# A change to a kernel

A Trainium2 kernel in raw Bass. Each change is traced through the code before it is run; then its result is given, and at the end why.

## The inputs

From the reference program:

~~~python
D_MODEL = 1024
BATCH = 1
SEQ = 256
DEPTH = 2
HEAD_DIM = 64
HGRN_WIDTH = D_MODEL // 4
HGRN_HEADS = HGRN_WIDTH // HEAD_DIM
HGRN_KEY_DIM = HEAD_DIM
HGRN_VAL_DIM = HEAD_DIM
HGRN_KEY_WIDTH = HGRN_HEADS * HGRN_KEY_DIM
HGRN_CHUNK = 64
ATTN_WIDTH = 3 * D_MODEL // 8
ATTN_HEADS = ATTN_WIDTH // HEAD_DIM
DILATED_PAIRS = ((128, 1), (512, 4), (2048, 16))
ATTN_BLOCK = 128
NUM_BUCKETS = 32
MAX_DISTANCE = 2048
SSM_WIDTH = D_MODEL - HGRN_WIDTH - ATTN_WIDTH
SSM_HEADS = SSM_WIDTH // HEAD_DIM
SSM_GROUPS = 2
SSM_STATE = 128
SSM_CONV = 4
SSM_CHUNK = 64
SSM_CONV_CH = SSM_WIDTH + 2 * SSM_GROUPS * SSM_STATE
MIX_WIDTH = HGRN_WIDTH + ATTN_WIDTH + SSM_WIDTH
IN_SIZES = (HGRN_KEY_WIDTH, HGRN_KEY_WIDTH, HGRN_WIDTH, HGRN_WIDTH, ATTN_WIDTH, ATTN_WIDTH, ATTN_WIDTH, SSM_WIDTH, SSM_CONV_CH, SSM_HEADS)
IN_COLS = 2 * HGRN_KEY_WIDTH + 2 * HGRN_WIDTH + 3 * ATTN_WIDTH + SSM_WIDTH + SSM_CONV_CH + SSM_HEADS
PEER_HEADS = 8
PEER_NKEYS = 128
PEER_DKEY = 128
def setup_inputs(seed=0):
    out = dict(first_inputs(seed))
    for name, value in second_inputs(seed + 1).items():
        if name != "x":
            out[name + "_2"] = value
    return out
def setup_inputs(seed=0):
    import zlib
    import numpy as np
    out = dict(_drawn_inputs(seed))
    spreads = {}
    factors = {'hgrn_norm_w': 5.056,
     'q_norm_w': 8.0,
     'k_norm_w': 8.0,
     'rel_bias': 2.783,
     'ssm_d': 4.402,
     'ffn_norm_w': 8.0,
     'ret_gn_2': 8.0,
     'sg_ln_2': 8.0,
     'norm_xa_2': 8.0,
     'norm_mem_2': 8.0,
     'norm_ffn_2': 3.745,
     'final_norm_2': 2.852}
    for name, (base, spread) in spreads.items():
        noise = np.random.default_rng([zlib.crc32(name.encode()), seed]).standard_normal(out[name].shape)
        drawn = base * np.exp(spread * noise) if base else spread * noise
        out[name] = jnp.asarray(drawn.astype(out[name].dtype))
    for name, factor in factors.items():
        out[name] = (out[name] * factor).astype(out[name].dtype)
    return out
~~~

## The kernel

This version passes the check below. Parts that the changes do not touch are left out, as marked.

~~~python
from collections import defaultdict
from contextlib import ExitStack, contextmanager
import numpy as np
import concourse.bass as bass
from concourse import mybir
ALU = mybir.AluOpType
ACT = mybir.ActivationFunctionType
AX = mybir.AxisListType
F32 = mybir.dt.float32
F32R = mybir.dt.float32r
U32 = mybir.dt.uint32
F16 = mybir.dt.float16
I32 = mybir.dt.int32
P = 128
T = 256
# ... lines 16 to 21 stand in the diff
BIG = 3e38
HEAD = 64
HG_HEADS, AT_HEADS, SS_HEADS = 4, 6, 6
HG_W, AT_W, SS_W = HG_HEADS * HEAD, AT_HEADS * HEAD, SS_HEADS * HEAD
# ... lines 26 to 38 left out
GROUP = 8
GROUPS_OF_TOKENS = T // GROUP
# ... lines 41 to 44 left out
STAGES = 4
GATES = T * NKEYS // 2
HELD = BLOCKS // 2
LATE_AT = GATES + 512 * HELD + 16
# ... lines 49 to 57 left out
for _n, _b in enumerate(LEAD_LOADS[4:]):
# ... lines 59 to 63 left out
FIRST_TURN = GATE_SPLIT[-1] + 1
OWN_X = FIRST_TURN + 2
# ... lines 66 to 70 left out
OUT_SLOTS = 3
HELD_SLOTS = 4
# ... lines 73 to 77 left out
HYBRID_BLOCKS = [
    ("w_in", 0, KD, 0, 512), ("w_in", 0, KD, 512, 256), ("w_in", 0, KD, 768, 512), ("w_in", 0, KD, 1280, 512),
    ("w_in", 0, KD, 2560, 512), ("w_in", 0, KD, 3072, 390), ("w_in", 0, KD, 1792, 512), ("w_in", 0, KD, 2304, 256),
    ("w_out", 0, KD, 0, 512), ("w_out", 0, KD, 512, 512),
    ("peer_w_query", 0, KD, 0, 512), ("peer_w_query", 0, KD, 512, 512),
]
MIX_ORDER = [(8, 0), (8, 1), (9, 0), (9, 1), (8, 2), (8, 3), (9, 2), (9, 3)]
FRONT = [(j, n) for j, block in enumerate(HYBRID_BLOCKS[:8]) for n in range(2 if block[4] == 256 else 4)] + MIX_ORDER
# ... lines 86 to 91 left out
def second_chunks():
# ... lines 93 to 97 left out
    for l in range(DEPTH):
# ... lines 99 to 125 left out
        for n in range(D_FF // 256):
            first = len(chunks)
            columns4(("f", n, 0), "w1_2", 256 * n)
            columns4(("f", n, 1), "w3_2", 256 * n)
            if l and n == 0:
                chunks[first + 1], chunks[first + 2] = chunks[first + 2], chunks[first + 1]
# ... lines 132 to 142 left out
AT = {c[0]: g for g, c in enumerate(CHUNKS)}
# ... lines 144 to 147 left out
for _name, _n in [("attn_norm", KD), ("ffn_norm", KD), ("mix_norm", KD), ("q_norm", 1), ("k_norm", 1),
# ... lines 149 to 152 left out
for _name, _n in [("norm_mix", KD), ("norm_xa", KD), ("norm_mem", KD), ("norm_ffn", KD), ("ret_gn", 4),
# ... lines 154 to 163 left out
    def __init__(self, before=None):
        self.known = before
        self.marks, self.per, self.turns, self.semaphores = {}, {}, {}, {}
class Program:
# ... lines 168 to 170 left out
    def count(self, name=None, stream=None):
        counted = stream or self.own_name
        self.counts[counted] += 1
        if name:
            name = self.named(name)
            assert name not in self.steps.marks, name
            self.steps.marks[name] = (counted, [(loop, base[counted]) for loop, _, base in self.path],
                                      self.counts[counted])
        return self.steps.semaphores[counted], 16 if stream else 1
# ... lines 180 to 203 left out
    def value(self, counted, loops, value, back=0):
# ... lines 205 to 211 left out
        for loop, base in loops:
# ... lines 213 to 218 left out
            if back and loop == shared[-1]:
                value -= back * per
# ... lines 221 to 226 left out
    def at(self, name, back=0):
        if self.steps.known is None:
            return self.steps.semaphores["dma_start"], 1
        marks = self.steps.known.marks
        if self.named(name) in marks:
            return self.value(*marks[self.named(name)], back)
        last = [f"{name}@hybrid{DEPTH - 1}"]
        return self.value(*marks[next(k for k in (name, *last) if k in marks)], back)
# ... lines 235 to 237 left out
def constants():
# ... lines 239 to 261 left out
    for n, span in enumerate(MASKED):
        at = 2 * (T + P) + REL + n * P
# ... lines 264 to 267 left out
        at = h * (T + P)
# ... lines 269 to 271 left out
    at = 4 * (T + P)
# ... lines 273 to 278 left out
def build(nc, dram, out, steps):
    ctx = ExitStack()
    with ctx:
        def sb(name, shape, dt=F32):
            return ctx.enter_context(nc.sbuf_tensor(name, shape, dt))
        for name in ("vector", "scalar", "tensor", "pool", *(f"dma_w{n}" for n in range(RAW_SLOTS)), "dma_down0", "dma_down1", "dma_up0",
                     "dma_up1", "dma_start", "dma_const", "dma_params", "dma_bias_out", "dma_bias_in", "dma_out", "dma_spill", "dma_front0", "dma_front1", "dma_back", *(f"dma_late{n}" for n in range(STAGES))):
            steps.semaphores[name] = ctx.enter_context(nc.semaphore(name))
# ... lines 287 to 292 stand in the diff
            pass
        RING = sb("ring", [P, 2, 4096])
# ... lines 295 to 302 stand in the diff
        STAT = sb("stat", [P, 128])
        with nc.sbuf_tensor("one_hot", [P, 3072], F32) as ONE:
            pass
        with nc.sbuf_tensor("hot_keys", [P, 2, 2, GROUP, P], F16) as HOT_KEYS, \
                nc.sbuf_tensor("hot_second0", [P, 2, GROUP, P], F16) as HOT2_EVEN:
            pass
        with nc.sbuf_tensor("out_hi", [P, OUT_SLOTS, D], F32R) as OUT_HI:
            pass
        with ExitStack() as second:
            second.enter_context(nc.sbuf_tensor("before_ya", [P, 3 * 512 + 8], F32))
            YA_HI = second.enter_context(nc.sbuf_tensor("ya_hi", [P, 2, T], F32R))
        GELU = sb("gelu", [P, 2, 512])
        sb("before_coef", [P, 8])
        COEF_HI, COEF_LO = sb("coef_hi", [P, 2, 512], F32R), sb("coef_lo", [P, 2, 512], F32R)
        KEYS = sb("keys", [P, P])
        sb("behind_keys", [P, 8])
        with nc.sbuf_tensor("out_lo", [P, OUT_SLOTS, D], F32R) as OUT_LO:
            pass
        with nc.sbuf_tensor("hot_second1", [P, 2, GROUP, P], F16) as HOT2_ODD:
            pass
        sb("odd_room", [P, 2 * GROUP * P])
        with nc.sbuf_tensor("hk_both", [P, GROUPS_OF_TOKENS, 2, GROUP, 2], F16) as HK_BOTH, \
                nc.sbuf_tensor("gate_parts", [P, GROUPS_OF_TOKENS, 2, GROUP, 2], F16) as PARTS:
            pass
# ... lines 327 to 329 left out
        with nc.sbuf_tensor("arena", [P, LATE_AT + STAGES * GROUP * 64], F32) as ARENA:
            pass
        with ExitStack() as second:
            def over(name, shape, dt=F32R):
                return second.enter_context(nc.sbuf_tensor(name, shape, dt))
            BRANCH_LO = over("branch_lo", [P, KD, T])
            over("before_mem", [P, N_SPAR], F32)
            MT_HI, MT_LO = over("mt_hi", [P, KD, T]), over("mt_lo", [P, KD, T])
            over("before_w", [P, 2 * KD * T + 8], F32)
# ... lines 339 to 344 left out
        with nc.sbuf_tensor("held_lo", [P, HELD, 512], F32R) as HELD_LO:
            pass
        with nc.sbuf_tensor("before_gate_hi", [P, 17 * 512 + 8], F32), nc.sbuf_tensor("gate_hi0", [P, D], F32R) as GATE_HI0, \
                nc.sbuf_tensor("before_lead_x", [P, 8], F32), \
                nc.sbuf_tensor("lead_x_hi", [P, KD, T], F32R) as LEAD_X_HI, nc.sbuf_tensor("lead_x_lo", [P, KD, T], F32R) as LEAD_X_LO, \
                \
                nc.sbuf_tensor("before_first", [P, 8], F32), nc.sbuf_tensor("first_hi", [P, 2, D], F32R) as FIRST_HI:
            pass
        sb("before_down", [P, 8])
        DOWN_HI, DOWN_LO = sb("down_hi", [P, 2, 2 * D], F32R), sb("down_lo", [P, 2, 2 * D], F32R)
        UP_HI, UP_LO = sb("up_hi", [P, 2, 2 * D], F32R), sb("up_lo", [P, 2, 2 * D], F32R)
        with nc.sbuf_tensor("gate_hi1", [P, D], F32R) as GATE_HI1, nc.sbuf_tensor("gate_hi2", [P, D], F32R) as GATE_HI2:
            pass
        sb("before_h_t_hi", [P, 8])
        with nc.sbuf_tensor("held_hi", [P, HELD_SLOTS, 512], F32R) as HELD_HI:
            pass
        HT_HI = sb("h_t_hi", [P, KD, T], F32R)
        NUMBERS = sb("numbers", [P, P], F16)
        PS = ctx.enter_context(nc.psum_tensor("ps", [P, 8, 512], F32))
# ... lines 364 to 369 left out
        mem_next = nc.dram_tensor("mem_next", [P, KD * T], F32, kind="Internal").ap()
# ... lines 371 to 396 left out
        DECAYED = {span: decayed[2 + n] for n, span in enumerate(SPANS)}
# ... lines 398 to 421 left out
        packed, at = [], 0
# ... lines 423 to 431 left out
        (SPAR, _, MT, MK, MV, _, Z3, YA, QKVG, ZG, GT, MER, QKR, QKT2, DM, MEMW), _ = carve(
            after_scr, N_SPAR, KD * T, KD * T, KD * T, TT * D, HI_SLOTS * CHUNK_SIZE + 16, N_Z3, 2 * T, TT * 1536,
            TT * 512, TT * 3 * D, TT * D, TT * 512, 4 * T, 4 * (T + P), DEPTH * KD)
# ... lines 435 to 438 left out
        QX, SX, PTX = QKVG[:, 0:KD * T], GT[:, 0:TT * 4 * T], GT[:, TT * 4 * T:2 * TT * 4 * T]
        ABC, RT, R = DM[:, 0:4 * T], SCR_[:, 2 * T:6 * T], QKR
        MEMX, MV, MER = (split(a, "p (t n) -> p t n", t=TT) for a in (MEMX, MV, MER))
        MT, MK, MEM_NEXT, QX = (split(a, "p (k t) -> p k t", k=KD) for a in (MT, MK, MEM_NEXT, QX))
# ... lines 443 to 460 left out
        def weight_block(sp, blocks, tag, l, j):
# ... lines 462 to 464 left out
            for half in range(2):
                kk = k // 2
                first = half * kk
                view = ring(j, k, w)[:, first:first + kk, :]
                cols = COLUMNS[name]
                ap = bass.AP(tensor=dram[name].tensor, offset=l * (D * cols) + (k0 + first) * P * cols + c0,
# ... lines 471 to 482 left out
        def split_block(sp, l, j, n):
# ... lines 484 to 488 left out
            ap = bass.AP(tensor=dram[name].tensor, offset=l * (D * cols) + k * n * P * cols + c0,
                         ap=[[cols, P], [P * cols, k], [1, w]])
            sp.e.dma_start(front_raw(j, n, RAW), ap).then_inc(*sp.count(f"h{j}c{n}_in", f"dma_w{slot}"))
        def front_high(a, *chunks):
            for j, n in chunks:
# ... lines 494 to 497 left out
                a.e.activation(front_hi(j, n), front_raw(j, n, RAW), ACT.Copy).then_inc(*a.count(f"h{j}c{n}_hi"))
        def front_low(v, *chunks):
            for j, n in chunks:
                v.e.wait_ge(*v.at(f"h{j}c{n}_hi"))
                v.e.tensor_tensor(front_raw(j, n, RAW_LO), front_raw(j, n, RAW), front_hi(j, n).bitcast(F32), ALU.subtract) \
                    .then_inc(*v.count(f"h{j}c{n}_lo"))
        def front_chunk(pe, j, n, tag, x, free=()):
# ... lines 505 to 510 left out
            last = KD // k - 1
            if j in (0, 4, 5, 10, 11):
                for c in range(-(-w // P)):
                    cw = min(P, w - c * P)
                    for kc in range(k):
                        for i, (y, z) in enumerate(((hi, x[0]), (hi, x[1]), (lo, x[0]))):
                            m = pe.e.matmul(PS[0:cw, 2 * (j % 2) + c // 2, (c % 2) * T:(c % 2 + 1) * T],
                                            y[:, kc, c * P:c * P + cw], z[:, k * n + kc, :],
                                            start=n == 0 and c % 2 == 0 and kc == 0 and i == 0,
                                            stop=n == last and kc == k - 1 and i == 2, skip_group_check=True)
            else:
                for t in range(TT):
                    o = slice(t * P, (t + 1) * P)
                    for kc in range(k):
                        for i, (z, y) in enumerate(((x[0], hi), (x[0], lo), (x[1], hi))):
                            m = pe.e.matmul(PS[:, 2 * (j % 2) + t, 0:w], z[:, k * n + kc, o], y[:, kc, :],
                                            start=n == 0 and kc == 0 and i == 0, stop=n == last and kc == k - 1 and i == 2)
# ... lines 528 to 563 left out
        def lead_high(a, b, js=(0, 1)):
            a.e.wait_ge(*a.at(f"down_in{b}"))
            for j in js:
                a.e.wait_ge(*a.at(lead_slot_free(b, j)))
                a.e.activation(lead_slot(b, j), lead_raw(b, j, RAW), ACT.Copy).then_inc(*a.count(f"lead_hi{b}{j}"))
# ... lines 569 to 642 left out
        def enter_high(a, s, half):
            for t in range(TT):
                o = (slice(None), slice(4 * half, 4 * half + 4), slice(t * P, (t + 1) * P))
                a.e.wait_ge(*a.at(f"m{t}{half}@in{s}"))
                a.e.activation(HT_HI[o], HT[o], ACT.Copy).then_inc(*a.count(f"h{t}{half}@in{s}"))
        def enter_low(v, s, t, half):
            o = (slice(None), slice(4 * half, 4 * half + 4), slice(t * P, (t + 1) * P))
            v.e.wait_ge(*v.at(f"h{t}{half}@in{s}"))
            v.e.tensor_tensor(HT_LO[o], HT[o], HT_HI[o].bitcast(F32), ALU.subtract).then_inc(*v.count(f"l{t}{half}@in{s}"))
# ... lines 652 to 752 left out
        def hybrid_scalar(a, l):
# ... lines 754 to 756 left out
            if l == 0:
                a.e.wait_ge(*a.at("bias_mm@in0"))
                a.e.activation(ONE[0:AT_HEADS, 0:REL], PS[0:AT_HEADS, 3, 0:REL], ACT.Copy).then_inc(*a.count("bias_sb@in0"))
# ... lines 760 to 779 left out
            for t in range(TT):
                a.e.activation(HV[:, t, :], PS[:, 2 + t, 0:HG_W], ACT.Copy, scale=STAT[:, 54 + t:55 + t]) \
# ... lines 782 to 793 left out
            if l == 0:
                a.e.wait_ge(*a.at("flip"))
                a.e.activation(BIAS1.rearrange("p (b h) s -> p b (h s)", b=3), PS[:, 4:7, :], ACT.Copy) \
# ... lines 797 to 800 left out
            a.e.activation(CROSS.rearrange("p (i n) -> p i n", i=2), PS[:, 6:8, 0:2 * P], ACT.Copy) \
# ... lines 802 to 805 left out
            a.e.activation(grams[0:CHUNK, :, :, CHUNK:P],
                           PS[0:CHUNK, 4:6, 0:T].rearrange("p i (n t) -> p i n t", t=CHUNK), ACT.Copy) \
# ... lines 808 to 810 left out
            def tokens_out(j):
                _, _, _, c0, w = HYBRID_BLOCKS[j]
                a.e.wait_ge(*a.at(f"h{j}_mm"))
                for t in range(TT):
                    a.e.activation(U[:, t, c0 - 768:c0 - 768 + w], PS[:, 2 * (j % 2) + t, 0:w], ACT.Copy,
# ... lines 816 to 827 left out
            for s in (0, 64):
                a.e.activation(grams[s:s + 32, :, :, s + 32:s + 64],
                               PS[s:s + 32, 6:8, :].rearrange("p i (n t) -> p i n t", t=P)[:, :, :, s + 32:s + 64],
                               ACT.Copy).then_inc(*a.count("merge32" if s else None))
# ... lines 832 to 846 left out
            a.e.activation(HEADS, PS[:, 4, :], ACT.Copy).then_inc(*a.count())
# ... lines 848 to 851 left out
            for c0, c1, w in ((0, 2, STAT[:, 57:58]), (2, 3, STAT[:, 57:58]), (3, 4, hpar("k_norm")), (4, 6, hpar("k_norm"))):
                a.e.activation(QKT[:, c0:c1, :].rearrange("p c t -> p (c t)"),
                               PS[:, 5 + c0 // 2, (c0 % 2) * T:(c0 % 2) * T + (c1 - c0) * T], ACT.Copy, scale=w) \
                    .then_inc(*a.count("qkt" if c1 == 6 else None))
            def taps(tiles, ready):
                a.e.wait_ge(*a.at(ready))
                for c in tiles:
                    a.e.activation(XC[:, c, :], XB[:, c, 0:T], ACT.Copy, scale=hpar("conv_w", c, c + 1)) \
# ... lines 860 to 878 left out
            for n in range(5):
                a.e.wait_ge(*a.at(f"pt{n}"))
                w = min(4, 18 - 4 * n) * P
                a.e.activation(PT.rearrange("p h k t -> p (h k t)")[:, n * 512:n * 512 + w], PS[:, PROB_BANKS[n], 0:w],
                               ACT.Copy).then_inc(*a.count(f"pt{n}_ev"))
# ... lines 884 to 914 left out
            a.e.activation(LEAD_X_HI[:, :, :], HT[:, :, :], ACT.Copy).then_inc(*a.count("lead_ht_hi"))
            lead_high(a, 0)
            for t in range(TT):
                for group in range(2):
                    a.e.wait_ge(*a.at(f"key_mm{t}{group}"))
                    for c in range(2):
                        to = SC[:, t, :, :].rearrange("p (h c) n -> p h c n", c=2)[:, 4 * group:4 * group + 4, c, :]
                        a.e.activation(to, PS[:, 4 - 4 * t + 2 * c + group, :].rearrange("p (h n) -> p h n", h=4), ACT.Copy) \
# ... lines 923 to 925 left out
            def act_out(b):
                a.e.wait_ge(*a.at(f"act_mm{b}"))
                a.e.activation(act_of(b), PS[:, act_bank(b), :], ACT.Gelu_apprx_tanh).then_inc(*a.count(f"act_ev{b}"))
            lead_high(a, LEAD_SPLIT[1])
            for b in range(LEAD):
                if b in LEAD_SPLIT and b not in LEAD_SPLIT[-2:]:
                    lead_high(a, LEAD_SPLIT[LEAD_SPLIT.index(b) + 2])
                if b == 5:
                    a.e.activation(HT_EXPERT[:, :, :], HT[:, :, :], ACT.Copy).then_inc(*a.count("ht_hi"))
# ... lines 935 to 942 left out
            def gates_out(n):
# ... lines 944 to 946 left out
                a.e.activation(gates_of(n), gate_sums(n), ACT.Copy, scale=1.0 / GATE_SCALE).then_inc(*a.count(f"gates{n}"))
# ... lines 948 to 960 left out
            def high(which, slot, name):
                to = DOWN_HI if which == "down" else UP_HI
                a.e.activation(to[:, slot, :], raw(which, slot), ACT.Copy).then_inc(*a.count(name))
            def up_high(b, j):
# ... lines 965 to 969 left out
                a.e.activation(OUT_HI[:, out_slot(b, j), :], up_raw(b, j), ACT.Copy).then_inc(*a.count(f"up_hi{b}{j}"))
            def held_high(b):
# ... lines 972 to 977 left out
                a.e.activation(held_slot(b), act_of(b), ACT.Copy).then_inc(*a.count(f"held_hi{b}"))
# ... lines 979 to 989 left out
                    a.e.wait_ge(*a.at(f"down_in{HELD + slot}"))
                    high("down", slot, f"down_hi_first{slot}")
            a.e.wait_ge(*a.at("up_first0"))
# ... lines 993 to 1005 stand in the diff
                a.e.wait_ge(*a.at("coef0"))
                a.e.wait_ge(*a.at("out0", back=1))
                coef_high(0, "coef_hi0")
                a.e.wait_ge(*a.at("up1", back=1))
                a.e.wait_ge(*a.at("out1", back=1))
# ... lines 1011 to 1016 stand in the diff
                a.e.wait_ge(*a.at("coef1"))
                a.e.wait_ge(*a.at("out1", back=1))
                coef_high(1, "coef_hi1")
                a.e.wait_ge(*a.at("up0"))
                a.e.wait_ge(*a.at("out0"))
# ... lines 1022 to 1027 stand in the diff
            coef_high(0, "coef_hi_last0")
            a.e.wait_ge(*a.at("up1"))
            a.e.wait_ge(*a.at("out1"))
# ... lines 1031 to 1036 stand in the diff
        def hybrid_tensor(pe, l):
            if l == 0:
                enter_turn(pe, 0, 0, 0)
                enter_turn(pe, 0, 1, 0)
# ... lines 1041 to 1044 left out
            front_chunk(pe, 0, 0, f"@in{l}", (HT_HI, HT_LO), [f"x01@in{l}"] if l else ())
            enter_turn(pe, l, 0, 1)
            enter_turn(pe, l, 1, 1)
            for j, n in FRONT[1:6]:
                if (j, n) == (0, 3):
                    root_rows(pe, l, DIAGONAL)
                front_chunk(pe, j, n, f"@in{l}", (HT_HI, HT_LO), ["bias_sb@in0"] if l == 0 and j == 1 else ())
# ... lines 1052 to 1058 left out
            def piece(j, n):
                free = [f"h{j - 2}_ev"] + (["pt4_ev"] if j == 7 else [])
                front_chunk(pe, j, n, f"@in{l}", (HT_HI, HT_LO), free if n == 0 else ())
# ... lines 1062 to 1212 left out
            for j, n in MIX_ORDER[:7]:
                if (j, n) == (9, 0):
                    mix_turn(pe, 1, "mix")
                front_chunk(pe, j, n, "mx", (HT_HI, HT_LO))
            query_turn(0)
            front_chunk(pe, *MIX_ORDER[7], "mx", (HT_HI, HT_LO))
            for j, n in QUERY_ORDER:
# ... lines 1220 to 1225 left out
                front_chunk(pe, j, n, "n2", (HT_HI, HT_EXPERT), [f"h{j - 2}_x1"] if n == 0 else ())
# ... lines 1227 to 1249 left out
            def act_quarter(b, q):
# ... lines 1251 to 1253 left out
                j, first = divmod(q, 2)
                for kc in range(4 * first, 4 * first + 4):
                    m = pe.e.matmul(PS[:, act_bank(b), j * T:(j + 1) * T],
                                    lead_raw(b, j, RAW)[:, kc * P:(kc + 1) * P], HT[:, kc, :],
                                    start=kc == 0, stop=kc == KD - 1)
                if q == 3:
                    m.then_inc(*pe.count(f"act_mm{b}"))
            def passes_quarter(b, q):
                j, first = divmod(q, 2)
                if q == 0:
                    pe.e.wait_ge(*pe.at("key_ev0" if b < 2 else f"act_ev{b - 2}"))
                if first == 0:
                    pe.e.wait_ge(*pe.at(f"lead_lo{b}{j}"))
# ... lines 1267 to 1273 stand in the diff
                if first:
                    m.then_inc(*pe.count(f"act_half{b}{j}"))
                if q == 3:
                    pe.mark(f"act_mm{b}")
            def act_part(b, q):
                if b == 0 or b in LEAD_SPLIT or b in GATE_SPLIT or b >= FIRST_TURN:
                    if b == OWN_X and q == 0:
# ... lines 1281 to 1301 left out
            for b in range(HELD):
                for j in range(2):
                    pe.e.wait_ge(*pe.at(f"held_lo{b}"))
                    pe.e.wait_ge(*pe.at(f"up_lo{b}{j}"))
                    for t in range(TT):
                        o = slice(j * T + t * P, j * T + (t + 1) * P)
                        hi, lo = held_slot(b)[:, o], HELD_LO[:, b, o]
                        for half in range(2):
                            c = slice(half * 512, (half + 1) * 512)
                            w_hi, w_lo = OUT_HI[:, out_slot(b, j), c], OUT_LO[:, out_slot(b, j), c]
                            for n, (x, w) in enumerate(((hi, w_hi), (hi, w_lo), (lo, w_hi))):
                                m = pe.e.matmul(PS[:, 2 * t + half, :], x, w, start=b == 0 and j == 0 and n == 0, stop=False,
                                                skip_group_check=True)
                    m.then_inc(*pe.count(f"out_mm{b}{j}"))
            def act_in_parts(b):
# ... lines 1317 to 1326 stand in the diff
                c = slice(j * T + t * P, j * T + (t + 1) * P)
                passes = ((COEF_HI, UP_HI), (COEF_HI, UP_LO), (COEF_LO, UP_HI))
                for n, (x, w) in enumerate(passes):
                    m = pe.e.matmul(PS[:, 2 * t + half, :], x[:, b, c], w[:, b, o], start=False,
                                    stop=last and n == 2, skip_group_check=True)
# ... lines 1332 to 1343 left out
                out_sums(1, 1, t, half, True).then_inc(*pe.count(f"out_last{t}{half}"))
            pe.e.wait_ge(*pe.at("down_lo_first1"))
            pe.e.wait_ge(*pe.at("ht_lo"))
            act_in_parts(0).then_inc(*pe.count("act_in_first"))
# ... lines 1348 to 1366 stand in the diff
            out_before(0, 0)
            out_before(1, 0)
            out_before(0, 1)
            pe.e.wait_ge(*pe.at("up_lo_last"))
# ... lines 1371 to 1378 left out
        def lower_bounds(v):
# ... lines 1380 to 1388 left out
            v.e.tensor_tensor(LB[:, 10:12], LB[:, 6:8], LB[:, 6:8], ALU.subtract).then_inc(*v.count())
            v.e.tensor_tensor(LB[:, 12:14], LB[:, 6:8], LB[:, 8:10], ALU.add).then_inc(*v.count())
            v.e.wait_ge(*v.mine())
            v.e.tensor_tensor(LB[:, 12:14], LB[:, 12:14], LB[:, 6:8], ALU.subtract).then_inc(*v.count())
            v.e.wait_ge(*v.at("bias_mm@in0"))
        def hybrid_vector(v, l):
# ... lines 1395 to 1467 left out
            def fall(span, to):
                n = T // span
                b = SUM.rearrange("p (n s) -> p n s", n=n)
                v.e.tensor_tensor(to, b, b[:, :, span - 1:span].broadcast_to([P, n, 2 * span]), ALU.subtract) \
                    .then_inc(*v.count(f"fall{span}"))
            v.e.tensor_tensor(W64.rearrange("p c n s -> p (c n) s"), chunks[0],
                              chunks[0][:, :, CHUNK - 1:CHUNK].broadcast_to([P, 8, CHUNK]), ALU.subtract) \
# ... lines 1475 to 1508 left out
            for n, span in enumerate(MASKED + [0]):
# ... lines 1510 to 1617 left out
            for h in (3, 4, 5, 0, 1, 2):
# ... lines 1619 to 1621 left out
                v.e.scalar_tensor_tensor(DEC[:, h, 0:T], row, CD[:, 0, h:h + 1], mask[:, 0:T], ALU.subtract,
                                         ALU.add).then_inc(*v.count())
                v.e.scalar_tensor_tensor(DEC[:, h, T:T + P], row[:, P:T], CD[:, 1, h:h + 1], mask[:, T:T + P],
                                         ALU.subtract, ALU.add) \
# ... lines 1626 to 1699 left out
            low_piece(v, "n2", 0, 0, HT_EXPERT)
            low_piece(v, "n2", 1, 0, HT_EXPERT)
# ... lines 1702 to 1706 left out
            low_piece(v, "n2", 0, 1, HT_EXPERT)
            low_piece(v, "n2", 1, 1, HT_EXPERT)
# ... lines 1709 to 1718 left out
            v.e.tensor_tensor(HT[:, :, :], HT[:, :, :], ROOT.unsqueeze(1).broadcast_to([P, KD, T]), ALU.mult).then_inc(*v.count("ht"))
            for j in (10, 11):
# ... lines 1721 to 1725 left out
                if j == 10:
                    v.e.wait_ge(*v.at("lead_ht_hi"))
                    v.e.tensor_tensor(LEAD_X_LO[:, :, :], HT[:, :, :], LEAD_X_HI[:, :, :].bitcast(F32), ALU.subtract) \
# ... lines 1729 to 1766 left out
            def up_low(b, j):
# ... lines 1768 to 1770 left out
                v.e.tensor_tensor(OUT_LO[:, out_slot(b, j), :], up_raw(b, j),
                                  OUT_HI[:, out_slot(b, j), :].bitcast(F32), ALU.subtract) \
                    .then_inc(*v.count(f"up_lo{b}{j}"))
            def low(which, slot, name):
                hi, lo = (DOWN_HI, DOWN_LO) if which == "down" else (UP_HI, UP_LO)
                v.e.tensor_tensor(lo[:, slot, :], raw(which, slot), hi[:, slot, :].bitcast(F32), ALU.subtract) \
                    .then_inc(*v.count(name))
            def held_low(b):
                up_low(b, 0)
                v.e.wait_ge(*v.at(f"held_hi{b}"))
                v.e.tensor_tensor(HELD_LO[:, b, :], act_of(b), held_slot(b).bitcast(F32), ALU.subtract) \
# ... lines 1782 to 1797 left out
            def coef(b, n2, name):
                act = GELU[:, b, :].rearrange("p (j t) -> p j t", j=2)
                v.e.tensor_tensor(act, act, G[:, :, bass.ds(n2, 2)].rearrange("p t j -> p j t"), ALU.mult) \
                    .then_inc(*v.count(name))
# ... lines 1802 to 1809 stand in the diff
                    coef_low(b, f"coef_lo{b}")
                    v.e.wait_ge(*v.at(f"down_hi{b}"))
                    low("down", b, f"down_lo{b}")
# ... lines 1813 to 1818 stand in the diff
                coef_low(b, f"coef_lo_last{b}")
                if b == 0:
                    v.e.wait_ge(*v.at("up_hi_last"))
# ... lines 1822 to 1830 left out
        def top_keys(v, t):
# ... lines 1832 to 1881 left out
            v.e.tensor_tensor(OFF[:, t, :].rearrange("p (h k) -> p h k", h=PEER_HEADS), BV,
                              BV[:, :, 0:1].broadcast_to([P, PEER_HEADS, TOPK]), ALU.subtract) \
# ... lines 1884 to 1896 left out
            v.e.tensor_tensor(U1, C, ROW, ALU.subtract).then_inc(*v.count())
# ... lines 1898 to 1933 left out
        def choice_gates(v):
# ... lines 1935 to 1943 left out
                                  BESTV[:, t, :].rearrange("p (h k) -> p h k", h=PEER_HEADS),
                                  STAT[:, 16 + 8 * t:24 + 8 * t].unsqueeze(2).broadcast_to([P, PEER_HEADS, TOPK]),
                                  ALU.mult).then_inc(*v.count("hkr" if t else None))
            for b, j in ((LEAD, 0), (LEAD, 1), (LEAD + 1, 0)):
# ... lines 1948 to 1954 stand in the diff
                o = slice(t * (P // GROUP), (t + 1) * (P // GROUP))
                def grouped(c):
                    return PS[:, t, c * P:(c + 1) * P].rearrange("p (g j) -> p g j", j=GROUP).unsqueeze(3) \
# ... lines 1958 to 1962 left out
                v.e.scalar_tensor_tensor(PARTS[:, o, 1, :, :], grouped(2), GATE_SCALE, PARTS[:, o, 0, :, :], ALU.mult, ALU.subtract) \
# ... lines 1964 to 1971 left out
        def load_chunk(sp, g):
# ... lines 1973 to 1976 left out
            ap = bass.AP(tensor=dram[src].tensor, offset=l * (ROWS.get(src, D) * cols) + k0 * P * cols + c0,
# ... lines 1978 to 1980 left out
        def split_scalar(a, g):
# ... lines 1982 to 1984 left out
            a.e.activation(W_HI[:, g % HI_SLOTS, :], RAW[:, g % RAW_SLOTS, :], ACT.Copy).then_inc(*a.count(f"c{g}_hi"))
        def split_vector(v, g):
            v.e.wait_ge(*v.at(f"c{g}_hi"))
            v.e.tensor_tensor(RAW_LO[:, g % RAW_SLOTS, :], RAW[:, g % RAW_SLOTS, :],
                              W_HI[:, g % HI_SLOTS, :].bitcast(F32), ALU.subtract).then_inc(*v.count(f"c{g}_lo"))
# ... lines 1990 to 2004 left out
        def norm_high(a, tag, pieces=PIECES):
            for t, half in pieces:
                a.e.wait_ge(*a.at(f"{tag}_m{t}{half}"))
                a.e.activation(HT_HI[:, 4 * half:4 * half + 4, t * P:(t + 1) * P],
                               HT[:, 4 * half:4 * half + 4, t * P:(t + 1) * P], ACT.Copy) \
# ... lines 2010 to 2032 left out
        def norm_turn(pe, tag, banks, free=()):
            for name in free:
                pe.e.wait_ge(*pe.at(name))
            for t, half in PIECES:
                pe.e.wait_ge(*pe.at(f"{tag}_xn{t}{half}"))
                for k in range(4):
                    m = pe.e.transpose(PS[:, banks[t] + half, k * P:(k + 1) * P],
                                       SCR[:, t, half * 512 + k * P:half * 512 + (k + 1) * P], IDENT)
                m.then_inc(*pe.count(f"{tag}_t{t}{half}"))
        def raw_turn(pe, tag, added, half, banks, free=()):
            for name in free:
                pe.e.wait_ge(*pe.at(name))
            for t in range(TT):
                pe.e.wait_ge(*pe.at(f"{added}{t}{half}"))
                for k in range(4):
                    m = pe.e.transpose(PS[:, banks[t] + half, k * P:(k + 1) * P],
                                       X[:, t, half * 512 + k * P:half * 512 + (k + 1) * P], IDENT)
                m.then_inc(*pe.count(f"{tag}_t{t}{half}"))
        def raw_pieces(v, tag, banks, weight, half):
            for t in range(TT):
                scaled_piece(v, tag, banks, weight, t, half)
            for t in range(TT):
                low_piece(v, tag, t, half)
        def scaled_piece(v, tag, banks, weight, t, half):
            v.e.wait_ge(*v.at(f"{tag}_t{t}{half}"))
            w = weight[:, 4 * half:4 * half + 4].unsqueeze(2).broadcast_to([P, 4, P])
            v.e.tensor_tensor(HT[:, 4 * half:4 * half + 4, t * P:(t + 1) * P],
                              PS[:, banks[t] + half, :].rearrange("p (k n) -> p k n", k=4), w, ALU.mult) \
                .then_inc(*v.count(f"{tag}_m{t}{half}"))
        def low_piece(v, tag, t, half, to=HT_LO):
            o = (slice(None), slice(4 * half, 4 * half + 4), slice(t * P, (t + 1) * P))
            v.e.wait_ge(*v.at(f"{tag}_h{t}{half}"))
            v.e.tensor_tensor(to[o], HT[o], HT_HI[o].bitcast(F32), ALU.subtract) \
                .then_inc(*v.count(f"{tag}_l{t}{half}"))
        def norm_low(v, tag, banks, weight, to=HT_LO):
            scaled_piece(v, tag, banks, weight, *PIECES[0])
            scaled_piece(v, tag, banks, weight, *PIECES[1])
            low_piece(v, tag, *PIECES[0], to)
            scaled_piece(v, tag, banks, weight, *PIECES[2])
            low_piece(v, tag, *PIECES[1], to)
            scaled_piece(v, tag, banks, weight, *PIECES[3])
            low_piece(v, tag, *PIECES[2], to)
            low_piece(v, tag, *PIECES[3], to)
        def add_half(v, name, bank, half, last, first=None, rooted=False):
            for t in range(TT):
                v.e.wait_ge(*v.at(first if first and t == 0 else last))
# ... lines 2079 to 2096 left out
        def second_pool(p):
            def params(l, name):
                p.e.dma_start(SPAR[:, 0:N_SECOND],
                              bass.AP(tensor=dram["second_par"].tensor, offset=l * (P * N_SECOND),
# ... lines 2101 to 2108 left out
            for l in range(DEPTH):
                p.e.dma_start(MEMW[:, l * n:(l + 1) * n],
                              bass.AP(tensor=dram["second_par"].tensor, offset=l * (P * N_SECOND) + o,
# ... lines 2112 to 2121 left out
            p.e.dma_start(FINAL, bass.AP(tensor=dram["final_norm_2"].tensor, offset=0, ap=[[0, P], [1, D]])) \
                .then_inc(*p.count("final_in", "dma_params"))
        def second_scalar(a):
# ... lines 2125 to 2130 left out
            def out_of_bank(to, bank, name, func=ACT.Copy, scale=1.0):
# ... lines 2132 to 2142 left out
            def mem_high(l, ready):
                for t, half in PIECES:
                    o = (slice(None), slice(4 * half, 4 * half + 4), slice(t * P, (t + 1) * P))
                    a.e.wait_ge(*a.at(ready(t, half)))
                    a.e.activation(MT_HI[o], MT[o], ACT.Copy).then_inc(*a.count(f"mt{l}_h{t}{half}"))
            for l in range(DEPTH):
# ... lines 2149 to 2184 left out
                for j in MIXED:
# ... lines 2186 to 2197 left out
                    if j == 13:
                        a.e.wait_ge(*a.at(f"conv{l}"))
                        a.e.activation(YA_HI[:, :, :], YA, ACT.Copy).then_inc(*a.count(f"ya{l}_hi"))
                    if j == 14:
                        upto(l, "s", 13, 3)
                        for t in range(TT):
                            o = (slice(None), slice(0, 4), slice(t * P, (t + 1) * P))
                            a.e.wait_ge(*a.at(f"rr{l}_m{t}"))
                            a.e.activation(BRANCH_HI[o], RT[o], ACT.Copy).then_inc(*a.count(f"rr{l}_h{t}"))
# ... lines 2207 to 2586 left out
        def second_vector(v):
# ... lines 2588 to 2596 left out
            def center(tag, src, dst, n, at):
# ... lines 2598 to 2612 left out
                for i in range(n):
                    v.e.tensor_scalar(dst(i), src(i), MER[:, 0, 640 + 2 * i:641 + 2 * i],
                                      STAT[:, sd + i:sd + i + 1], ALU.subtract, ALU.mult).then_inc(*v.count())
# ... lines 2616 to 2639 left out
            for l in range(DEPTH):
# ... lines 2641 to 2771 left out
                for t in range(TT):
                    o = (slice(None), slice(0, 4), slice(t * P, (t + 1) * P))
                    v.e.wait_ge(*v.at(f"rr{l}_h{t}"))
                    v.e.tensor_tensor(BRANCH_LO[:, 2:6, t * P:(t + 1) * P], RT[o], BRANCH_HI[o].bitcast(F32),
                                      ALU.subtract).then_inc(*v.count(f"rr{l}_l{t}"))
# ... lines 2777 to 2796 left out
                def merged_low(half, *key):
                    upto(l, *key)
                    for t in range(TT):
                        o = (slice(None), slice(4 * half, 4 * half + 4), slice(t * P, (t + 1) * P))
                        v.e.wait_ge(*v.at(f"mg{l}_h{t}{half}"))
                        v.e.tensor_tensor(HT_LO[o], PS[:, MERGE_BANKS[half] + t, :].rearrange("p (k n) -> p k n", k=4),
                                          HT_HI[o].bitcast(F32), ALU.subtract).then_inc(*v.count(f"mg{l}_l{t}{half}"))
# ... lines 2804 to 2907 left out
        def _(eng):
# ... lines 2909 to 2916 left out
            for l in sp.layers("hybrid", DEPTH):
# ... lines 2918 to 2954 left out
                with sp.loop("peer", BLOCKS // 4 - 1) as i:
                    for b in range(2):
                        sp.e.wait_ge(*sp.at(f"down_lo{b}", back=1))
                        peer_block(sp, "down", i * 2 + (BLOCKS // 2 + 2 + b), b, l, f"down{b}")
                    sp.e.wait_ge(*sp.at("up_lo0", back=1))
# ... lines 2960 to 2980 left out
        def _(eng):
# ... lines 2982 to 2989 left out
            a.e.activation(SCR[:, 0, :], SCR[:, 0, :], ACT.Copy, scale=STAT[:, 54:55]).then_inc(*a.count("result0"))
# ... lines 2991 to 3064 left out
~~~

## The check

Each version is built for the chip and then run in the instruction-level simulator with its race detector on. The run must end, and the outputs must be finite and agree with the reference within bounds. A version can fail by a data race, a semaphore race, a deadlock, NaN or inf, wrong values, a read of memory that it has not written, or a refusal by the build. The simulator fills memory that was never written with NaN and refuses most reads of bytes that still belong to an earlier tile.

## Change 1, to the kernel above

~~~diff
--- before.py
+++ after.py
@@ -16,6 +16,7 @@
 D = 1024
 TT = T // P
 KD = D // P
+TO_EXPERT = 10656
 DEPTH = 2
 EPS = 1e-6
 NEG = -1e30
@@ -287,6 +288,8 @@
         X = sb("x_res", [P, TT, D])
         with nc.sbuf_tensor("h_t", [P, KD, T], F32) as HT:
             pass
+        with nc.sbuf_tensor("token_parts", [P, TO_EXPERT + KD * T], F32R) as TOKEN_PARTS:
+            pass
         HT_LO = sb("h_t_lo", [P, KD, T], F32R)
         sb("before_ring", [P, 8])
         with nc.sbuf_tensor("ring_lo", [P, RAW_SLOTS, CHUNK_SIZE], F32R) as RAW_LO:
@@ -295,8 +298,7 @@
         RAW = RING[:, :, :].rearrange("p a (b n) -> p (a b) n", n=CHUNK_SIZE)
         COMMON = sb("common_sb", [P, N_COMMON])
         sb("before_phase", [P, 8])
-        with nc.sbuf_tensor("h_t_expert", [P, KD, T], F32R) as HT_EXPERT:
-            pass
+        X_LO, HT_EXPERT = (TOKEN_PARTS[:, a:a + KD * T].rearrange("p (k t) -> p k t", t=T) for a in (0, TO_EXPERT))
         PHASE = sb("phase_sb", [P, max(N_PHASE_CONST, KD * T)])
         HPAR = sb("hybrid_params", [P, N_HYBRID])
         LB = sb("lower", [P, 16])
@@ -993,13 +995,18 @@
             a.e.wait_ge(*a.at(f"out_mm{HELD - 5}1"))
             high("up", 0, "up_hi_first")
             def gelu(b, name):
-                a.e.activation(GELU[:, b, :], PS[:, 4 + b, :], ACT.Gelu_apprx_tanh).then_inc(*a.count(name))
+                a.e.activation(GELU[:, b, :], GELU[:, b, :], ACT.Gelu_apprx_tanh).then_inc(*a.count(name))
+            def act_low(b, name):
+                a.e.activation(GELU[:, b, :].rearrange("p (j t) -> p j t", j=2), PS[:, 4 + 2 * b:6 + 2 * b, 0:T], ACT.Copy) \
+                    .then_inc(*a.count(name))
             def coef_high(b, name):
                 a.e.activation(COEF_HI[:, b, :], GELU[:, b, :], ACT.Copy).then_inc(*a.count(name))
             a.e.wait_ge(*a.at("act_in_first"))
             with a.loop("peer", BLOCKS // 4 - 1):
                 a.e.wait_ge(*a.at("act_in0", back=1))
                 a.e.wait_ge(*a.at("coef_lo0", back=1))
+                act_low(0, "act_low0")
+                a.e.wait_ge(*a.at("act_sum0"))
                 gelu(0, "gelu0")
                 a.e.wait_ge(*a.at("down0"))
                 high("down", 0, "down_hi0")
@@ -1011,6 +1018,8 @@
                 high("up", 1, "up_hi1")
                 a.e.wait_ge(*a.at("act_in1"))
                 a.e.wait_ge(*a.at("coef_lo1", back=1))
+                act_low(1, "act_low1")
+                a.e.wait_ge(*a.at("act_sum1"))
                 gelu(1, "gelu1")
                 a.e.wait_ge(*a.at("down1"))
                 high("down", 1, "down_hi1")
@@ -1022,6 +1031,8 @@
                 high("up", 0, "up_hi0")
             a.e.wait_ge(*a.at("act_in0"))
             a.e.wait_ge(*a.at("coef_lo0"))
+            act_low(0, "act_low_last0")
+            a.e.wait_ge(*a.at("act_sum_last0"))
             gelu(0, "gelu_last0")
             a.e.wait_ge(*a.at("coef_last0"))
             a.e.wait_ge(*a.at("out0"))
@@ -1031,6 +1042,8 @@
             high("up", 1, "up_hi_last")
             a.e.wait_ge(*a.at("act_in_last"))
             a.e.wait_ge(*a.at("coef_lo1"))
+            act_low(1, "act_low_last1")
+            a.e.wait_ge(*a.at("act_sum_last1"))
             gelu(1, "gelu_last1")
             a.e.wait_ge(*a.at("coef_last1"))
             coef_high(1, "coef_hi_last1")
@@ -1267,7 +1280,7 @@
                 hi, lo = lead_slot(b, j), lead_raw(b, j, RAW_LO)
                 for kc in range(4 * first, 4 * first + 4):
                     o = slice(kc * P, (kc + 1) * P)
-                    x_hi, x_lo = (LEAD_X_HI, LEAD_X_LO) if b < OWN_X else (HT_EXPERT, HT_LO)
+                    x_hi, x_lo = (LEAD_X_HI, LEAD_X_LO) if b < OWN_X else (HT_EXPERT, X_LO)
                     for n, (w, x) in enumerate(((hi, x_hi), (hi, x_lo), (lo, x_hi))):
                         m = pe.e.matmul(PS[:, act_bank(b), j * T:(j + 1) * T], w[:, o], x[:, kc, :],
                                         start=kc == 0 and n == 0, stop=kc == KD - 1 and n == 2)
@@ -1317,10 +1330,13 @@
                 for j in range(2):
                     for kc in range(KD):
                         o = slice(j * D + kc * P, j * D + (kc + 1) * P)
-                        passes = ((DOWN_HI, HT_EXPERT), (DOWN_HI, HT_LO), (DOWN_LO, HT_EXPERT))
-                        for n, (w, x) in enumerate(passes):
-                            m = pe.e.matmul(PS[:, 4 + b, j * T:(j + 1) * T], w[:, b, o], x[:, kc, :],
-                                            start=kc == 0 and n == 0, stop=kc == KD - 1 and n == 2)
+                        first = TOKEN_PARTS[:, kc * T:kc * T + 1]
+                        low_and_high = bass.AP(tensor=first.tensor, offset=first.offset,
+                                               ap=[first.ap[0], [TO_EXPERT, 2], [1, T]])
+                        pe.e.matmul(PS[:, 4 + 2 * b + j, :], DOWN_HI[:, b, o], low_and_high,
+                                    start=kc == 0, stop=False, skip_group_check=True)
+                        m = pe.e.matmul(PS[:, 4 + 2 * b + j, T:2 * T], DOWN_LO[:, b, o], HT_EXPERT[:, kc, :],
+                                        start=False, stop=kc == KD - 1, skip_group_check=True)
                 return m
             def out_sums(b, j, t, half, last=False):
                 o = slice(j * D + half * 512, j * D + (half + 1) * 512)
@@ -1348,19 +1364,19 @@
             with pe.loop("peer", BLOCKS // 4 - 1):
                 pe.e.wait_ge(*pe.at("up_lo_first"))
                 pe.e.wait_ge(*pe.at("down_lo1", back=1))
-                pe.e.wait_ge(*pe.at("gelu1", back=1))
+                pe.e.wait_ge(*pe.at("act_sum1", back=1))
                 act_in_parts(1).then_inc(*pe.count("act_in1"))
                 pe.e.wait_ge(*pe.at("up_lo0", back=1))
                 pe.e.wait_ge(*pe.at("coef_lo0"))
                 out_of_parts(0).then_inc(*pe.count("out0"))
                 pe.e.wait_ge(*pe.at("down_lo0"))
-                pe.e.wait_ge(*pe.at("gelu0"))
+                pe.e.wait_ge(*pe.at("act_sum0"))
                 act_in_parts(0).then_inc(*pe.count("act_in0"))
                 pe.e.wait_ge(*pe.at("up_lo1"))
                 pe.e.wait_ge(*pe.at("coef_lo1"))
                 out_of_parts(1).then_inc(*pe.count("out1"))
             pe.e.wait_ge(*pe.at("down_lo1"))
-            pe.e.wait_ge(*pe.at("gelu1"))
+            pe.e.wait_ge(*pe.at("act_sum1"))
             act_in_parts(1).then_inc(*pe.count("act_in_last"))
             pe.e.wait_ge(*pe.at("up_lo0"))
             pe.e.wait_ge(*pe.at("coef_lo_last0"))
@@ -1802,8 +1818,14 @@
             def coef_low(b, name):
                 v.e.tensor_tensor(COEF_LO[:, b, :], GELU[:, b, :], COEF_HI[:, b, :].bitcast(F32), ALU.subtract) \
                     .then_inc(*v.count(name))
+            def act_sum(b, name):
+                banks = PS[:, 4 + 2 * b:6 + 2 * b, :]
+                act = GELU[:, b, :].rearrange("p (j t) -> p j t", j=2)
+                v.e.tensor_tensor(act, banks[:, :, T:2 * T], act, ALU.add).then_inc(*v.count(name))
             with v.loop("peer", BLOCKS // 4 - 1) as i:
                 for b in range(2):
+                    v.e.wait_ge(*v.at(f"act_low{b}"))
+                    act_sum(b, f"act_sum{b}")
                     v.e.wait_ge(*v.at(f"gelu{b}"))
                     coef(b, i * 4 + 2 * b, f"coef{b}")
                     v.e.wait_ge(*v.at(f"coef_hi{b}"))
@@ -1813,6 +1835,8 @@
                     v.e.wait_ge(*v.at(f"up_hi{1 - b}"))
                     low("up", 1 - b, f"up_lo{1 - b}")
             for b in range(2):
+                v.e.wait_ge(*v.at(f"act_low_last{b}"))
+                act_sum(b, f"act_sum_last{b}")
                 v.e.wait_ge(*v.at(f"gelu_last{b}"))
                 coef(b, NKEYS // 2 - 4 + 2 * b, f"coef_last{b}")
                 v.e.wait_ge(*v.at(f"coef_hi_last{b}"))
@@ -1948,7 +1972,7 @@
                 lead_low(v, b, j)
             v.e.wait_ge(*v.at("ht_hi"))
             v.e.wait_ge(*v.at(f"act_mm{max(b for b in range(1, LEAD) if b not in LEAD_SPLIT)}"))
-            v.e.tensor_tensor(HT_LO[:, :, :], HT[:, :, :], HT_EXPERT[:, :, :].bitcast(F32), ALU.subtract) \
+            v.e.tensor_tensor(X_LO, HT[:, :, :], HT_EXPERT.bitcast(F32), ALU.subtract) \
                 .then_inc(*v.count("ht_lo"))
             for t in range(TT):
                 v.e.wait_ge(*v.at(f"hk_t{t}"))
~~~

### Trace

1. The hunks, in order.
- `TO_EXPERT = 10656`: a new element offset.
- `token_parts`, [P, 12704] F32R, is opened and closed just before `h_t_lo`, so it is an alias starting where `HT_LO` starts.
- `h_t_expert` is removed. `X_LO` and `HT_EXPERT` become views of `TOKEN_PARTS` at 0 and 10656.
- Scalar: `gelu` runs in place on `GELU`. The new `act_low` copies columns 0:256 of banks 4+2b and 5+2b. Waits on `act_sum*` are added at four sites.
- `passes_quarter` reads `X_LO` instead of `HT_LO`.
- `act_in_parts`: two matmuls per kc into bank 4+2b+j, with a hand-built moving operand.
- The tensor loop waits on `act_sum*` instead of `gelu*`.
- Vector: the new `act_sum` adds columns 256:512 of those banks onto `GELU`.
- The `ht_lo` write goes to `X_LO`.

2. Does `TO_EXPERT` land where the old alias lay? Elements between the start of `h_t_lo` and the start of `phase_sb`:
- `h_t_lo`: 8 × 256 = 2048
- `before_ring`: 8
- `ring`: 2 × 4096 = 8192
- `common_sb`: N_COMMON
- `before_phase`: 8

The sum is 10256 + N_COMMON, which equals 10656 when N_COMMON, with padding, is 400. That constant is in lines left out, so the match cannot be confirmed. The alias needs 12704 × 4 = 50816 bytes per partition and is released at once, near the start of allocation. Persistent space does not grow.

3. Who writes `HT_EXPERT` and `X_LO` under the new name before the first read?
- In the query stage, `low_piece(v, "n2", t, half, HT_EXPERT)` writes all four pieces through the new view, and `front_chunk(..., (HT_HI, HT_EXPERT))` reads the same view.
- At `b == 5` scalar rewrites it whole (`ht_hi`).
- Vector writes `X_LO` whole after waiting on `ht_hi`, and counts `ht_lo`.
- The tensor engine has `wait_ge(pe.at("ht_lo"))` before `act_in_first`.
- In `passes_quarter`, `X_LO` is used only for `b >= OWN_X`. The wait under `if b == OWN_X and q == 0:` is left out, and the hunk changes only the name there.
- Later users of `HT_LO` write it first under their own name (`enter_low`, `low_piece`, `merged_low`).

Both halves of `token_parts` that are read have a writer under that name.

4. Is `low_and_high` a legal moving operand? Its pattern is `[first.ap[0], [10656, 2], [1, 256]]`.
- Dim 0 steps one row of 12704 elements.
- The Trainium skill, "SBUF — State Buffer", says later dims are element steps along the partition and must fit a 16-bit step field. 10656 is below 32768.
- At kc = 0 it reads 0:256 and 10656:10912. At kc = 7 it reads 1792:2048 and 12448:12704, which ends exactly at the row's end.
- No step crosses a row, so the flat reading and the same-partition reading agree.
- It streams 512 columns into `PS[:, bank, :]`, one bank of 512 fp32. Both operands are F32R.

5. Does the arithmetic match the old three passes? Per bank:
- Columns 0:256 collect DOWN_HI·X_LO over kc = 0..7.
- Columns 256:512 collect DOWN_HI·HT_EXPERT plus DOWN_LO·HT_EXPERT.
- `start=kc == 0` sits on the first matmul only, and that matmul writes all 512 columns. The Trainium skill, "PSUM — Partial Sum Buffer", says the flag clears the bits of that bank alone and the write sets them again. Every later matmul therefore adds.
- j = 0 and j = 1 use different banks, so neither clears the other's bits.
- `act_low` puts the low half in `GELU[p, b, j, t]`, `act_sum` adds the high half in the same (j, t) order, and `gelu` follows.

All three products are present once. `act_sum` has one PSUM input and one SBUF input, which is allowed, and `act_low` reads fp32 PSUM over two banks through dim 1 of `PS`.

6. Is the handoff within the loop ordered? For b = 0, trip 0:
- Scalar waits on `act_in_first`, then runs `act_low0`.
- Vector waits on `act_low0`, runs `act_sum0`.
- Scalar waits on `act_sum0`, runs `gelu0`.
- Vector waits on `gelu0`, runs `coef0`.
- The tensor engine waits on `act_sum0` before rewriting banks 4 and 5. `act_sum0` itself followed `act_low0`, so both readers are finished.

Scalar and vector never touch one bank together: `act_low0` (banks 4, 5) can overlap only vector work on SBUF or on banks 6, 7. In a middle trip, `act_in1` waits on `act_sum1` with `back=1`, which frees 6 and 7. `act_low` overwrites `GELU[:, b]` after `coef_lo{b}` with `back=1`, and that followed `coef_hi{b}`, the other reader. After the last trip, `act_in_last` waits on `act_sum1`, and `act_low_last0` waits on `act_in0` and `coef_lo0`.

7. Can the new waits form a cycle? The vector order per b is act_sum, coef, coef_low, down low, up low.
- `act_sum0` of trip i needs `act_low0`, which needs `act_in0` and `coef_lo0` of trip i−1.
- `act_in0` of trip i−1 needed `down_lo0` and `act_sum0` of trip i−1, both earlier on vector.
- `act_sum1` needs `act_low1`, which needs `act_in1`. That needs `down_lo1` and `act_sum1` of the previous trip.
- Vector reaches `act_sum1` after `up_lo1`, and scalar issues `up_hi1` before `act_low1`.
- In the tail, vector passes `up_hi_last` before `act_sum_last1`, and scalar issues it before `act_low_last1`.

Every edge points backwards in these orders. At trip 0 the `back=1` wait on `act_sum1` falls on a vector count from before the loop, which vector reaches without needing anything inside the loop.

8. Are banks 5, 6 and 7 free at their first new write? `act_in_first` now writes bank 5 as well as 4, and the first `act_in1` writes 6 and 7.
- The printed waits before them include `down_lo_first1`, `ht_lo` and `up_lo_first`.
- `up_lo_first` is the vector low of `up_hi_first`, which scalar issues just before the loop. It follows the scalar functions `act_out` and `gates_out` in the text, so scalar's earlier PSUM reads are counted before it.
- Bank 5 is written earlier than before. It now depends on `down_lo_first1`, which comes from `down_hi_first1`, issued on scalar in the held phase. The held matmuls before it wait on `held_lo{b}`, which follows `held_hi{b}`, a read of `act_of(b)`, the output of `act_out`.
- `act_bank`, `gate_sums` and some users of banks 6 and 7 are in lines left out.

The printed chain shows no unordered reader.

9. Weighing. No printed line gives a race, a cycle, an unwritten read or an illegal operand. The riskiest new access is the matmul write into banks 5 to 7. In the loop it is closed by `pe.e.wait_ge(*pe.at("act_sum1", back=1))` and `pe.e.wait_ge(*pe.at("act_sum0"))`, and on entry by `down_lo_first1` and `up_lo_first`. The remaining doubts are the unprinted N_COMMON behind 10656 and the unprinted bank users. The version is expected to pass.

Verdict before the run: it passes the check (chance of passing: 80 in 100).

### Result

The version passed the check. It also gave the right result on a Trainium2 chip.

## Why change 1 passed

A near version read memory that it had not written, or went out of bounds:

~~~text
RuntimeError: Attempt to read data for sbuf tensor token_parts (id: 8) accessed memory that's potentially conflicting with
  - h_t_lo (line 284, 
~~~

From that version to this one:

~~~diff
--- before.py
+++ after.py
@@ -299,6 +299,5 @@
         COMMON = sb("common_sb", [P, N_COMMON])
         sb("before_phase", [P, 8])
-        with nc.sbuf_tensor("h_t_expert", [P, KD, T], F32R) as HT_EXPERT:
-            pass
+        X_LO, HT_EXPERT = (TOKEN_PARTS[:, a:a + KD * T].rearrange("p (k t) -> p k t", t=T) for a in (0, TO_EXPERT))
         PHASE = sb("phase_sb", [P, max(N_PHASE_CONST, KD * T)])
         HPAR = sb("hybrid_params", [P, N_HYBRID])
@@ -1282,5 +1281,5 @@
                 for kc in range(4 * first, 4 * first + 4):
                     o = slice(kc * P, (kc + 1) * P)
-                    x_hi, x_lo = (LEAD_X_HI, LEAD_X_LO) if b < OWN_X else (HT_EXPERT, HT_LO)
+                    x_hi, x_lo = (LEAD_X_HI, LEAD_X_LO) if b < OWN_X else (HT_EXPERT, X_LO)
                     for n, (w, x) in enumerate(((hi, x_hi), (hi, x_lo), (lo, x_hi))):
                         m = pe.e.matmul(PS[:, act_bank(b), j * T:(j + 1) * T], w[:, o], x[:, kc, :],
@@ -1974,5 +1973,5 @@
             v.e.wait_ge(*v.at("ht_hi"))
             v.e.wait_ge(*v.at(f"act_mm{max(b for b in range(1, LEAD) if b not in LEAD_SPLIT)}"))
-            v.e.tensor_tensor(HT_LO[:, :, :], HT[:, :, :], HT_EXPERT[:, :, :].bitcast(F32), ALU.subtract) \
+            v.e.tensor_tensor(X_LO, HT[:, :, :], HT_EXPERT.bitcast(F32), ALU.subtract) \
                 .then_inc(*v.count("ht_lo"))
             for t in range(TT):
~~~

The change could most easily have broken at `low_and_high`, the new moving operand of `act_in_parts`. It reads `token_parts` at `kc * T` and at `TO_EXPERT + kc * T`. That tensor is an alias that starts on the bytes of `h_t_lo`. The rule comes from the check and the message: the simulator refuses most reads under one tensor's name of bytes last written under another's.

In the near version the vector engine wrote the low half through `HT_LO[:, :, :]`, and `HT_EXPERT` was the separate tensor `h_t_expert`. The message names `token_parts` as the tensor read and `h_t_lo` as the conflict. The pair is likely the first matmul of `act_in_first`, reading elements 0:256, against the `ht_lo` write.

This version makes both halves views: `X_LO, HT_EXPERT = (TOKEN_PARTS[:, a:a + KD * T]...`. The write becomes `v.e.tensor_tensor(X_LO, HT[:, :, :], HT_EXPERT.bitcast(F32), ALU.subtract)`, so elements 0:2048 are written under `token_parts`, and `pe.e.wait_ge(*pe.at("ht_lo"))` stands before `act_in_first`. Elements 10656:12704 are written under the same name at `ht_hi`. The read in `passes_quarter` moves to `X_LO` so that it follows the new writer. The low halves share their bytes under either name, so the refusal likely concerns naming alone; the near version on a chip is not run.

The trace in hindsight. Step 3 decided it: it asked who writes each half under the name `token_parts` and found `ht_hi`, `ht_lo` and the wait on `ht_lo`. Step 2 rested on the left-out `N_COMMON`, step 3 on the left-out wait under `b == OWN_X`, and step 8 on `act_bank`, `gate_sums` and other left-out bank users. The pass settles that offset 10656 overwrites nothing still needed, and that the race detector found no unordered access to banks 5 to 7. Step 9 ranked those bank writes as the riskiest access, while the near version failed at the aliased read that step 3 had closed.

To carry over. When a change adds an alias tensor so that one operand can span two buffers, check that every range read through the alias was last written under the alias's name, and that the other readers of that data move to the same name.
